# A change to a kernel

A Trainium2 kernel in raw Bass. Each change is traced through the code before it is run; then its result is given, and at the end why.

## The inputs

From the reference program:

~~~python
D_MODEL = 2048
BATCH = 1
SEQ = 256
DEPTH = 1
CHUNK = 64
QBLOCK = 128
EPS = 1e-6
MLA_HEADS = 8
MLA_NOPE = 128
MLA_ROPE = 64
MLA_V = 128
MLA_QK = MLA_NOPE + MLA_ROPE
Q_LORA = 512
KV_LORA = 256
ROPE_THETA = 10000.0
DSA_HEADS = 8
DSA_HD = 128
IDX_HEADS = 16
IDX_HD = 64
DSA_TOPK = 256
REL_BUCKETS = 32
REL_MAX_DIST = 128
PEER_HEADS = 8
PEER_NKEYS = 128
PEER_EXPERTS = PEER_NKEYS * PEER_NKEYS
PEER_DKEY = 256
PEER_TOPK = 16
MIX_WIDTH = MLA_HEADS * MLA_V + DSA_HEADS * DSA_HD
IN_SPLITS = (Q_LORA, KV_LORA, MLA_ROPE,
             DSA_HEADS * DSA_HD, DSA_HEADS * DSA_HD, DSA_HEADS * DSA_HD,
             IDX_HEADS * IDX_HD, IDX_HD, IDX_HEADS)
IN_WIDTH = sum(IN_SPLITS)
IN_OFFSETS = tuple(int(o) for o in np.cumsum(IN_SPLITS)[:-1])
kernel_name = "hybrid_mla_dsa_peer_block"
_drawn_inputs = setup_inputs
def setup_inputs(seed: int = 0) -> dict:
    key = jax.random.key(seed)
    ks = jax.random.split(key, 20)
    f32 = jnp.float32
    def nrm(k, shape, scale):
        return jax.random.normal(k, shape, f32) * scale
    def gain(k, shape):
        return 1.0 + 0.01 * jax.random.normal(k, shape, f32)
    return {
        "x": nrm(ks[0], (BATCH, SEQ, D_MODEL), 1.0),
        "g_attn": gain(ks[1], (DEPTH, D_MODEL)),
        "w_in": nrm(ks[2], (DEPTH, D_MODEL, IN_WIDTH), D_MODEL ** -0.5),
        "g_cq": gain(ks[3], (DEPTH, Q_LORA)),
        "g_ckv": gain(ks[4], (DEPTH, KV_LORA)),
        "w_uq": nrm(ks[5], (DEPTH, Q_LORA, MLA_HEADS * MLA_QK), Q_LORA ** -0.5),
        "w_ukv": nrm(ks[6], (DEPTH, KV_LORA, MLA_HEADS * (MLA_NOPE + MLA_V)), KV_LORA ** -0.5),
        "g_mla_q": gain(ks[7], (DEPTH, MLA_QK)),
        "g_mla_k": gain(ks[8], (DEPTH, MLA_QK)),
        "g_dsa_q": gain(ks[9], (DEPTH, DSA_HD)),
        "g_dsa_k": gain(ks[10], (DEPTH, DSA_HD)),
        "rel_bias": nrm(ks[11], (REL_BUCKETS, DSA_HEADS), 0.5),
        "w_o": nrm(ks[12], (DEPTH, MIX_WIDTH, D_MODEL), MIX_WIDTH ** -0.5),
        "g_ffn": gain(ks[13], (DEPTH, D_MODEL)),
        "w_pq": nrm(ks[14], (DEPTH, D_MODEL, PEER_HEADS * PEER_DKEY), D_MODEL ** -0.5),
        "sub_keys": nrm(ks[15], (DEPTH, PEER_HEADS, 2, PEER_NKEYS, PEER_DKEY // 2), (PEER_DKEY // 2) ** -0.5),
        "u_tab": nrm(ks[16], (DEPTH, PEER_EXPERTS, D_MODEL), D_MODEL ** -0.5),
        "v_tab": nrm(ks[17], (DEPTH, PEER_EXPERTS, D_MODEL), PEER_HEADS ** -0.5),
    }
def setup_inputs(seed=0):
    import zlib
    import numpy as np
    out = dict(_drawn_inputs(seed))
    spreads = {}
    factors = {'g_cq': 8.0,
     'g_ckv': 7.848,
     'g_mla_q': 8.0,
     'g_mla_k': 8.0,
     'g_dsa_q': 41.918,
     'g_dsa_k': 42.111,
     'g_ffn': 24.16,
     'rel_bias': 6.302}
    for name, (base, spread) in spreads.items():
        noise = np.random.default_rng([zlib.crc32(name.encode()), seed]).standard_normal(out[name].shape)
        drawn = base * np.exp(spread * noise) if base else spread * noise
        out[name] = __import__('jax').numpy.asarray(drawn.astype(out[name].dtype))
    for name, factor in factors.items():
        out[name] = (out[name] * factor).astype(out[name].dtype)
    return out
~~~

## The kernel

This version passes the check below. Parts that the changes do not touch are left out, as marked.

~~~python
import math
from contextlib import ExitStack
import concourse.bass as bass
import numpy as np
from concourse import mybir
def build_block(nc, io):
    F32 = mybir.dt.float32
    F32R = mybir.dt.float32r
    U32 = mybir.dt.uint32
    ALU = mybir.AluOpType
    ACT = mybir.ActivationFunctionType
    AX = mybir.AxisListType.X
    ds = bass.ds
    P = 128
    SEQ, D = io["x"].shape
    TT = SEQ // P
    KD = D // P
    IN_W = io["w_in"].shape[1]
    QL, CKV, ROPE = 512, 256, 64
    NH, NOPE, HD = 8, 128, 128
# ... lines 21 to 23 left out
    TOPK, NKEY = 16, 128
    EPS = 1e-6
    MASKED, REMOVED = -1.0e30, -3.0e38
# ... lines 27 to 29 left out
    O_VD = O_KD + NH * HD
    O_QI = O_VD + NH * HD
    O_KI = O_QI + IH * ID
# ... lines 33 to 39 stand in the diff
    B_IN = 0
    B_WO = B_IN + U_IN
    B_PQ = B_WO + U_WO
    B_U = B_PQ + U_PQ
    B_V = B_U + 2 * NKEY
    B_END = B_V + 2 * NKEY
    with ExitStack() as ctx:
        def sb(name, shape, dt=F32):
            return ctx.enter_context(nc.sbuf_tensor(name, shape, dt))
        def sem(name):
            return ctx.enter_context(nc.semaphore(name))
        acts = sb("acts", [P, NKEY * SEQ])
# ... lines 52 to 59 stand in the diff
        iota = sb("iota", [P, P])
        eps = sb("eps", [P, 1])
        gains = sb("gains", [P, 2 * KD + 10])
        slotT = sb("slotT", [P, 3, SEQ])
        early = sb("early", [P, 1536])
        stat = sb("stat", [P, 288])
        ps = ctx.enter_context(nc.psum_tensor("ps", [P, 8, 512], F32))
        G_ATTN, G_FFN, G_CQ, G_CKV, G_MQ, G_MK, G_DQ, G_DK = 0, KD, 2 * KD, 2 * KD + 4, 2 * KD + 6, 2 * KD + 7, 2 * KD + 8, 2 * KD + 9
        ckvT = early[:, 0:512].rearrange("p (k t) -> p k t", k=2)
        chunk_mask = early[:, 512:1024].rearrange("p (b s) -> p b s", b=TT)
        kpad = early[:, 1024:1280].rearrange("p (r d) -> p r d", r=2)
        rope_tab = early[:, 1280:1408].rearrange("p (f b c) -> p f b c", f=2, b=TT)
        rope_gain = early[:, 1408:1536].rearrange("p (f c) -> p f c", f=2)
# ... lines 73 to 78 stand in the diff
        A_WU = TT * IN_W
        w_uq = region(A_WU, 6144).rearrange("p (k n) -> p k n", k=4)
        w_ukv = region(A_WU + 6144, 4096).rearrange("p (k n) -> p k n", k=2)
        head_view = lambda at, n=8: region(at, n * SEQ).rearrange("p (h t) -> p h t", h=n)
# ... lines 83 to 101 left out
        probT = [proj[1][:, O_KD + 512 * i:O_KD + 512 * i + 512] for i in range(2)]
        bias_vec = region(A_WU, 512)
        xs = [region(D * b, D) for b in range(TT)]
# ... lines 105 to 123 stand in the diff
        ss_kr = stat[:, 12:14]
        ss_h = stat[:, 16:80].rearrange("p (b k h) -> p b k h", b=TT, k=4)
        rs_h = stat[:, 80:144].rearrange("p (b k h) -> p b k h", b=TT, k=4)
# ... lines 127 to 134 stand in the diff
        x_root, xn_done, xT_mm, hThi_done, hTlo_done = sem("x_root"), sem("xn_done"), sem("xT_mm"), sem("hThi_done"), sem("hTlo_done")
        proj_done = sem("proj_done")
        c_root, cn_done, cT_mm, cT_done, up_mm, up_done = sem("c_root"), sem("cn_done"), sem("cT_mm"), sem("cT_done"), sem("up_mm"), sem("up_done")
        sq_done, red_done, ss_done, h_root = sem("sq_done"), sem("red_done"), sem("ss_done"), sem("h_root")
        tok_ready, headT_mm, headT_done = sem("tok_ready"), sem("headT_mm"), sem("headT_done")
        dot_mm, relu_done, acc_done = sem("dot_mm"), sem("relu_done"), sem("acc_done")
# ... lines 141 to 147 stand in the diff
        JOBS = [(g, pr, b) for g in range(2) for pr in range(NH // 2) for b in range(TT)]
        kv_h = [kv[b].rearrange("p (h d) -> p h d", h=NH) for b in range(TT)]
        qm_h = [qm[b].rearrange("p (h d) -> p h d", h=NH) for b in range(TT)]
# ... lines 151 to 176 left out
        def width(n):
            return 512 if not isinstance(n, int) or n < N_IN - 1 else LAST_W
        @block.sync
# ... lines 180 to 186 stand in the diff
                sp.dma_start(dst, src).then_inc(raw_ready[j % NRAW], 16)
            sp.dma_start(acts[:, 0:TT * D].rearrange("p (b d) -> p b d", b=TT), io["x"].rearrange("(b p) d -> p b d", p=P)).then_inc(x_in, 16)
            sp.dma_start(ident[:, :], io["ident"]).then_inc(const_in, 16)
            sp.dma_start(eps[:, :], io["eps"]).then_inc(gain_in, 16)
            sp.dma_start(gains[:, :], io["gains"]).then_inc(gain_in, 16)
# ... lines 192 to 221 left out
        def _(pool):
# ... lines 223 to 229 left out
            pool.dma_start(io["bias_scratch"], acts[0:8, A_WU:A_WU + 512].unsqueeze(1).to_broadcast([8, P, 512])).then_inc(vec_out, 16)
            pool.wait_ge(vec_out, 16)
            for b in range(TT):
                first = SEQ - 1 - b * P
# ... lines 234 to 237 left out
            pool.wait_ge(ylo_done, len(JOBS))
            pool.dma_start(acts[:, 0:TT * D].rearrange("p (b d) -> p b d", b=TT), io["x"].rearrange("(b p) d -> p b d", p=P)).then_inc(x_back, 16)
            pool.dma_start(subk, io["sub_keys"]).then_inc(subk_in, 16)
# ... lines 241 to 247 stand in the diff
            links = [0]
            def link(*ins):
                for i in ins:
# ... lines 251 to 262 stand in the diff
            def norm_hi(first, gain):
                for k in range(KD):
                    act.wait_ge(xT_mm, first + k + 1)
                    nc.scalar.activation(hT_hi[:, k, :], ps[:, k % 8, 0:SEQ], ACT.Copy,
                                         scale=gains[:, gain + k:gain + k + 1]).then_inc(hThi_done, 1)
            act.wait_ge(x_in, 16)
            act.wait_ge(gain_in, 32)
# ... lines 270 to 282 stand in the diff
            in_block(1, 1)
            with act.Fori(1, N_IN // 2 - 1) as i:
                in_block(i * 2, 0)
                in_block(i * 2 + 1, 1)
            in_block(N_IN - 2, 0)
            in_block(N_IN - 1, 1)
            proj_out(N_IN - 1, 1)
            act.wait_ge(proj_done, N_IN)
# ... lines 291 to 323 left out
            for c in range(TT * IH // 2):
                S = P * (c // (IH // 2) + 1)
# ... lines 326 to 329 left out
            def exps(j):
                S = P * (JOBS[j][2] + 1)
                act.wait_ge(logit_done, j + 1)
                for hh in range(2):
                    part = logit[j % 2][:, hh * S:hh * S + S]
                    ins = nc.scalar.activation(part, part, ACT.Exp, bias=j_nmax[:, 2 * j + hh:2 * j + hh + 1],
                                               accum_out=j_sum[:, 2 * j + hh:2 * j + hh + 1])
                ins.then_inc(exp_done, 1)
            def probT_out(j):
                S = P * (JOBS[j][2] + 1)
# ... lines 340 to 362 left out
            def chunk_pair(i, base, out):
                for j in range(4):
                    split_hi(i * 4 + (base + j), j)
                    if j == 1 and not (isinstance(i, int) and i == 0):
                        out(i * 2 - 1, 1)
# ... lines 368 to 374 stand in the diff
                chunk_pair(i, B_PQ, queries_out)
            queries_out(15, 1)
            for g in range(8):
# ... lines 378 to 401 stand in the diff
            with act.Fori(1, NKEY // 2) as i:
                expert_pair(i)
        @block.vector
        def _(dve):
            links = [0]
            V = nc.vector
            def link(*ins):
                for i in ins:
# ... lines 410 to 418 stand in the diff
                for b in range(TT):
                    V.tensor_scalar(xn[b], xs[b], rs_x[:, b:b + 1], None, ALU.mult).then_inc(xn_done, 1)
            def norm_lo(nth, gain):
                for k in range(KD):
                    dve.wait_ge(hThi_done, nth * KD + k + 1)
                    V.scalar_tensor_tensor(hT_lo[:, k, :], ps[:, k % 8, 0:SEQ], gains[:, gain + k:gain + k + 1],
                                           hT_hi[:, k, :].bitcast(F32), ALU.mult, ALU.subtract).then_inc(hTlo_done, 1)
            link(V.memset(kpad, 0.0))
            dve.wait_ge(vec_mm, 1)
            V.tensor_copy(acts[0:8, A_WU:A_WU + 512], ps[0:8, 7, :]).then_inc(vec_ready, 1)
            norm_scale(0)
            norm_lo(0, G_ATTN)
            with dve.Fori(0, (N_IN - 1) * 2) as i:
# ... lines 432 to 438 stand in the diff
                V.tensor_scalar(proj[b][:, O_CQ:O_CQ + QL], proj[b][:, O_CQ:O_CQ + QL], rs_c[:, b:b + 1], None, ALU.mult).then_inc(cn_done, 1)
                V.tensor_scalar(proj[b][:, O_CKV:O_CKV + CKV], proj[b][:, O_CKV:O_CKV + CKV], rs_c[:, 2 + b:3 + b], None, ALU.mult).then_inc(cn_done, 1)
            for i, (src, bank, banks, b, kind) in enumerate(SQUARES):
# ... lines 442 to 444 left out
                V.tensor_reduce(ss_h[:, b, kind, :], sq, AX, ALU.add).then_inc(red_done, 1)
            dve.wait_ge(red_done, len(SQUARES))
            for b in range(TT):
                V.tensor_scalar(ss_h[:, b, 1, :], ss_h[:, b, 1, :], ss_kr[:, b:b + 1], None, ALU.add).then_inc(ss_done, 1)
# ... lines 449 to 454 left out
            for b in range(TT):
# ... lines 456 to 466 left out
                half = ROPE // 2
# ... lines 468 to 495 left out
            for c in range(TT * IH // 2):
                b, pr = c // (IH // 2), c % (IH // 2)
                S = P * (b + 1)
# ... lines 499 to 511 left out
            for b in range(TT):
                S = P * (b + 1)
# ... lines 514 to 520 left out
            def logits(j):
                g, pr, b = JOBS[j]
                S = P * (b + 1)
# ... lines 524 to 527 left out
                for hh in range(2):
                    h = 2 * pr + hh
                    add = bias[b][:, h, 0:S] if g else chunk_mask[:, b, 0:S]
# ... lines 531 to 534 left out
            def normalise(j):
                S = P * (JOBS[j][2] + 1)
                dve.wait_ge(exp_done, j + 1)
                link(V.reciprocal(j_rec[:, 2 * j:2 * j + 2], j_sum[:, 2 * j:2 * j + 2]))
                for hh in range(2):
                    part = logit[j % 2][:, hh * S:hh * S + S]
                    ins = V.tensor_scalar(part, part, j_rec[:, 2 * j + hh:2 * j + hh + 1], None, ALU.mult)
                ins.then_inc(prob_done, 1)
            def y_lo(j):
# ... lines 544 to 546 left out
                V.tensor_tensor(hT_lo[:, k:k + 2, b * P:b * P + P], ps[:, 4 + j % 2, 0:256].rearrange("p (h t) -> p h t", h=2),
                                hT_hi[:, k:k + 2, b * P:b * P + P].bitcast(F32), ALU.subtract).then_inc(ylo_done, 1)
            for step in range(len(JOBS) + 2):
                if step < len(JOBS):
                    logits(step)
                if 1 <= step <= len(JOBS):
                    normalise(step - 1)
# ... lines 554 to 560 stand in the diff
            for n in range(D // 512):
                for j in range(8):
                    split_lo(B_WO + 8 * n + j, j)
# ... lines 564 to 567 left out
            residual(D // 512 - 1)
            norm_scale(1)
            norm_lo(1, G_FFN)
# ... lines 571 to 624 stand in the diff
                    V.tensor_scalar(hot0[k], iota[:, :], slotT_flat[:, ds(g * 4 + k, 1)], slotT_flat[:, ds(g * 4 + (k + 2 * SEQ), 1)],
                                    ALU.is_equal, ALU.mult).then_inc(hot_done, 1)
            def gate(g, par):
# ... lines 628 to 645 stand in the diff
                        dve.wait_ge(ehi_done, i * 2 + (j // 2 + 1))
                        V.tensor_tensor(elo[j // 2][:, :], acts[:, ds(i * (2 * SEQ) + (j // 2) * SEQ, SEQ)], ehi[j // 2][:, :].bitcast(F32),
                                        ALU.subtract).then_inc(elo_done, 1)
                    split_lo(i * 4 + (B_V + j), j)
# ... lines 650 to 656 stand in the diff
        @block.tensor
        def _(pe):
            mm = nc.tensor.matmul
            pe.wait_ge(hot_in, 32)
            mm(ps[0:8, 7, :], acts[0:32, A_BIAS + 512:A_BIAS + 520], acts[0:32, A_BIAS:A_BIAS + 512], start=True, stop=True).then_inc(vec_mm, 1)
            def norm_transpose(nth):
                pe.wait_ge(xn_done, TT * nth + TT)
                for k in range(KD):
                    if k == 7 and nth == 0:
                        pe.wait_ge(vec_ready, 1)
                    if k >= 8:
                        pe.wait_ge(hTlo_done, nth * KD + k - 7)
                    for b in range(TT):
                        ins = nc.tensor.transpose(ps[:, k % 8, b * P:b * P + P], xn[b][:, k * P:k * P + P], ident[:, :])
                    ins.then_inc(xT_mm, 1)
# ... lines 672 to 689 stand in the diff
            with pe.Fori(1, N_IN // 2 - 1) as i:
                for par in range(2):
                    pe.wait_ge(proj_done, i * 2 + (par - 1))
                    tall_block(0, i * 2 + par, par, 512)
            for n in (N_IN - 2, N_IN - 1):
# ... lines 695 to 697 left out
            for k in range(6):
                off = O_CQ + P * k if k < 4 else O_CKV + P * (k - 4)
                for b in range(TT):
                    ins = nc.tensor.transpose(ps[:, k, b * P:b * P + P], proj[b][:, off:off + P], ident[:, :])
# ... lines 702 to 704 left out
            for g in range(14):
# ... lines 706 to 709 left out
                for k in range(ks):
                    ins = mm(ps[:, g % 8, :], src[:, k, b * P:b * P + P], w[:, k, :], start=k == 0, stop=k == ks - 1)
                ins.then_inc(up_mm, 1)
            pe.wait_ge(h_root, 4)
            for g, (srcs, dst, gain, need) in enumerate(GROUPS):
# ... lines 715 to 717 left out
                for i, src in enumerate(srcs):
                    ins = nc.tensor.transpose(ps[:, g % 8, i * P:i * P + P], src, ident[:, :])
                ins.then_inc(headT_mm, 1)
            pe.wait_ge(headT_done, len(GROUPS))
            for c in range(TT * IH // 2):
                b, pr = c // (IH // 2), c % (IH // 2)
                S = P * (b + 1)
                if c >= 2:
                    pe.wait_ge(relu_done, c - 1)
                for r in range(2):
                    ins = mm(ps[:, 6 + c % 2, r * S:r * S + S], qiT[:, pr, b * P:b * P + P], kiT[:, r, 0:S], start=True, stop=True)
                ins.then_inc(dot_mm, 1)
            def products(j):
                g, pr, b = JOBS[j]
                S = P * (b + 1)
# ... lines 733 to 735 left out
                for hh in range(2):
                    h = 2 * pr + hh
                    out = ps[:, j % 2, hh * S:hh * S + S]
                    if g == 0:
                        mm(out, qTn[:, h, t], kTn[:, h, 0:S], start=True, stop=False)
                        ins = mm(out, qTr[:, h, t], kTr[:, pr, 0:S], start=False, stop=True)
                    else:
                        ins = mm(out, qdT[:, h, t], kdT[:, h, 0:S], start=True, stop=True)
                ins.then_inc(logit_mm, 1)
            def prob_transpose(j):
# ... lines 746 to 749 left out
                for i in range(2 * (b + 1)):
                    ins = nc.tensor.transpose(ps[:, 2 + j % 2, i * P:i * P + P], logit[j % 2][:, i * P:i * P + P], ident[:, :])
                ins.then_inc(pT_mm, 1)
            def values(j):
# ... lines 754 to 757 left out
                for hh in range(2):
                    h = 2 * pr + hh
                    for s in range(b + 1):
                        v = proj[s][:, O_VD + h * HD:O_VD + h * HD + HD] if g else kv_h[s][:, h, NOPE:NOPE + HD]
                        i = hh * (b + 1) + s
                        ins = mm(ps[:, 4 + j % 2, hh * P:hh * P + P], v, probT[j % 2][:, i * P:i * P + P], start=s == 0, stop=s == b)
# ... lines 764 to 772 left out
            tall_block(B_WO, 0, 0, 512)
            tall_block(B_WO, 1, 1, 512)
            for n in (2, 3):
                pe.wait_ge(x2_done, TT * (n - 1))
# ... lines 777 to 797 stand in the diff
                wide_pair(i, B_PQ, qr_done)
            pe.wait_ge(qr_done, 16)
            pe.wait_ge(subk_in, 16)
            for g in range(8):
                b, q = g // 4, g % 4
                if g >= 4:
                    pe.wait_ge(score_done, g - 3)
                for i in range(4):
# ... lines 806 to 845 stand in the diff
            expert_pair(NKEY // 2 - 1, False, True)
    return nc
def t5_bucket_of_distance(rel):
# ... lines 849 to 852 left out
def shape_constants(seq):
    half, chunk, tiles = 32, 64, seq // 128
# ... lines 855 to 862 left out
    made = {
        "ident": np.eye(128), "iota": np.tile(np.arange(128), (128, 1)), "eps": np.full((128, 1), 1e-6),
# ... lines 865 to 867 left out
def kernel(**inputs):
# ... lines 869 to 887 left out
    io = {n[3:]: nc.dram_tensor(n, v.shape, _mybir.dt.from_np(v.dtype), kind="ExternalInput").ap() for n, v in arrays.items()}
    io["out"] = nc.dram_tensor("out_0", (seq, d), f32, kind="ExternalOutput").ap()
    io["x2_scratch"] = nc.dram_tensor("x2_scratch", (seq, d), f32, kind="Internal").ap()
    io["bias_scratch"] = nc.dram_tensor("bias_scratch", (8, 128, 512), f32, kind="Internal").ap()
# ... lines 892 to 894 left out
~~~

## The check

Each version is built for the chip and then run in the instruction-level simulator with its race detector on. The run must end, and the outputs must be finite and agree with the reference within bounds. A version can fail by a data race, a semaphore race, a deadlock, NaN or inf, wrong values, a read of memory that it has not written, or a refusal by the build. The simulator fills memory that was never written with NaN and refuses most reads of bytes that still belong to an earlier tile.

## Change 1, to the kernel above

~~~diff
--- before.py
+++ after.py
@@ -33,7 +33,8 @@
     O_WI = O_KI + ID
     assert O_WI + IH == IN_W
     UNIT = 1024
-    NRAW, NPART = 4, 2
+    PIECE = UNIT // 2
+    NRAW, NPART = 4, 4
     N_IN = -(-IN_W // 512)
     LAST_W = IN_W - 512 * (N_IN - 1)
     U_IN, U_WO, U_PQ = 8 * N_IN, 8 * (D // 512), 2 * 16
@@ -52,8 +53,8 @@
         hT_hi = sb("hT_hi", [P, KD, SEQ], F32R)
         hT_lo = sb("hT_lo", [P, KD, SEQ], F32R)
         raw = [sb(f"raw{i}", [P, UNIT]) for i in range(NRAW)]
-        whi = [sb(f"w_hi{i}", [P, UNIT], F32R) for i in range(NPART)]
-        wlo = [sb(f"w_lo{i}", [P, UNIT], F32R) for i in range(NPART)]
+        whi = [sb(f"w_hi{i}", [P, PIECE], F32R) for i in range(NPART)]
+        wlo = [sb(f"w_lo{i}", [P, PIECE], F32R) for i in range(NPART)]
         ehi = [sb(f"e_hi{i}", [P, SEQ], F32R) for i in range(2)]
         elo = [sb(f"e_lo{i}", [P, SEQ], F32R) for i in range(2)]
         ident = sb("ident", [P, P])
@@ -73,6 +74,7 @@
         krot = early[:, 0:512]
         hot1 = [early[:, 128 * i:128 * i + 128] for i in range(4)]
         hot0 = [early[:, 512 + 128 * i:512 + 128 * i + 128] for i in range(4)]
+        gelu_buf = [early[:, 1024 + SEQ * i:1024 + SEQ * i + SEQ] for i in range(2)]
         def region(at, n):
             return acts[:, at:at + n]
         proj = [region(b * IN_W, IN_W) for b in range(TT)]
@@ -105,19 +107,18 @@
         xn = [region(TT * D + D * b, D) for b in range(TT)]
         qr = region(2 * TT * D, 16 * SEQ).rearrange("p (c t) -> p c t", c=16)
         subk = region(2 * TT * D + 16 * SEQ, 16 * NKEY).rearrange("p (c n) -> p c n", c=16)
-        A_TK = 20480
-        cand = region(A_TK, 2048)
-        pick = region(A_TK + 2048, 2048)
-        top_v = region(A_TK + 4096, 256).rearrange("p (c j) -> p c j", c=16)
-        top_iu = region(A_TK + 4352, 256).bitcast(U32).rearrange("p (c j) -> p c j", c=16)
-        top_i = region(A_TK + 4608, 256).rearrange("p (c j) -> p c j", c=16)
-        c_v = region(A_TK + 4864, 128).rearrange("p (h j) -> p h j", h=NH)
-        c_iu = region(A_TK + 4992, 128).bitcast(U32).rearrange("p (h j) -> p h j", h=NH)
-        c_digit_u = region(A_TK + 5120, 256).bitcast(U32).rearrange("p (f h j) -> p f h j", f=2, h=NH)
-        c_digit = region(A_TK + 5376, 256).rearrange("p (f h j) -> p f h j", f=2, h=NH)
-        slot = region(A_TK + 5632, 384).rearrange("p (f s) -> p f s", f=3)
-        gate_sum = region(A_TK + 6016, 16)
-        score = [region(A_TK + 8192 + 2048 * b, 2048).rearrange("p (c n) -> p c n", c=16) for b in range(TT)]
+        A_SCORE = NKEY * SEQ - TT * 2048
+        A_TK = A_SCORE - 2560
+        score = [region(A_SCORE + 2048 * b, 2048).rearrange("p (c n) -> p c n", c=16) for b in range(TT)]
+        A_SLOT = A_TK
+        slot = region(A_SLOT, 3 * SEQ).rearrange("p (f s) -> p f s", f=3)
+        h_score = region(A_TK + 768, 256).rearrange("p (f n) -> p f n", f=2)
+        cand = region(A_TK + 1024, 256)
+        pick = region(A_TK + 1280, 512).rearrange("p (f k j) -> p f k j", f=2, k=TOPK)
+        pair16 = lambda at: region(A_TK + 1792 + at, 32).rearrange("p (f j) -> p f j", f=2)
+        top_v, top_iu, top_i, c_digit_u, c_digit = pair16(0), pair16(32).bitcast(U32), pair16(64), pair16(96).bitcast(U32), pair16(128)
+        c_v, c_iu = region(A_TK + 1952, 16), region(A_TK + 1968, 16).bitcast(U32)
+        gate_sum = region(A_TK + 1984, 32).rearrange("p (f j) -> p f j", f=2)
         acts_e = acts[:, :].rearrange("p (e t) -> p e t", t=SEQ)
         ss_x, rs_x = stat[:, 0:2], stat[:, 2:4]
         ss_c, rs_c = stat[:, 4:8], stat[:, 8:12]
@@ -127,8 +128,9 @@
         j_max, j_nmax = stat[:, 144:176], stat[:, 176:208]
         j_sum, j_rec = stat[:, 208:240], stat[:, 240:272]
         top8 = stat[:, 272:280]
+        carrier = stat[:, 280:281]
         raw_ready = [sem(f"raw_ready{i}") for i in range(NRAW)]
-        hi_done, lo_done, unit_used = sem("hi_done"), sem("lo_done"), sem("unit_used")
+        hi_done, lo_done, piece_used = sem("hi_done"), sem("lo_done"), sem("piece_used")
         x_in, const_in, gain_in, mask_in, wu_in = sem("x_in"), sem("const_in"), sem("gain_in"), sem("mask_in"), sem("wu_in")
         hot_in, vec_mm, vec_ready, vec_out, bias_in = sem("hot_in"), sem("vec_mm"), sem("vec_ready"), sem("vec_out"), sem("bias_in")
         x_back, subk_in, x2_done, x2_stored, x2_back = sem("x_back"), sem("subk_in"), sem("x2_done"), sem("x2_stored"), sem("x2_back")
@@ -141,7 +143,8 @@
         logit_mm, logit_done, exp_done, prob_done = sem("logit_mm"), sem("logit_done"), sem("exp_done"), sem("prob_done")
         pT_mm, pT_done, y_mm, yhi_done, ylo_done = sem("pT_mm"), sem("pT_done"), sem("y_mm"), sem("yhi_done"), sem("ylo_done")
         qr_done, score_mm, score_done = sem("qr_done"), sem("score_mm"), sem("score_done")
-        cmax_done, cexp_done, slot_done, slotT_mm, slotT_done = sem("cmax_done"), sem("cexp_done"), sem("slot_done"), sem("slotT_mm"), sem("slotT_done")
+        head_step, slot_ready, cexp_done, slot_done = sem("head_step"), sem("slot_ready"), sem("cexp_done"), sem("slot_done")
+        slotT_mm, slotT_done, ones_set, applied = sem("slotT_mm"), sem("slotT_done"), sem("ones_set"), sem("applied")
         gelu_done, hot_done, gate_mm, gated = sem("gelu_done"), sem("hot_done"), sem("gate_mm"), sem("gated")
         ehi_done, elo_done, out_ready, out_sent = sem("ehi_done"), sem("elo_done"), sem("out_ready"), sem("out_sent")
         dve_chain, act_chain = sem("dve_chain"), sem("act_chain")
@@ -180,7 +183,7 @@
         def _(sp):
             def load(u, j, src):
                 if not (isinstance(u, int) and u < NRAW):
-                    sp.wait_ge(lo_done, u - (NRAW - 1))
+                    sp.wait_ge(lo_done, u * 2 - 2 * (NRAW - 1))
                 dst = raw[j % NRAW][:, 0:src.free_size()]
                 if len(src.shape) == 3:
                     dst = dst.rearrange("p (k n) -> p k n", k=src.shape[1])
@@ -241,7 +244,14 @@
             pool.wait_ge(x2_done, 8)
             pool.dma_start(io["x2_scratch"].rearrange("(b p) d -> p b d", p=P), acts[:, 0:TT * D].rearrange("p (b d) -> p b d", b=TT)).then_inc(x2_stored, 16)
             pool.wait_ge(x2_stored, 16)
-            pool.wait_ge(unit_used, B_V + 4 * TT * D // SEQ)
+            half = NKEY * SEQ // 2
+            pool.memset(region(half, A_TK - half), 1.0).then_inc(ones_set, 1)
+            pool.wait_ge(slot_ready, NH)
+            pool.memset(region(A_SCORE, 2048), 1.0).then_inc(ones_set, 1)
+            pool.wait_ge(slotT_mm, TT)
+            pool.memset(region(A_TK, 2560), 1.0)
+            pool.memset(region(A_SCORE + 2048, 2048), 1.0).then_inc(ones_set, 1)
+            pool.wait_ge(piece_used, 2 * B_V + 4 * (TT * D // SEQ))
             pool.dma_start(acts[:, 0:TT * D].rearrange("p (b d) -> p b d", b=TT), io["x2_scratch"].rearrange("(b p) d -> p b d", p=P)).then_inc(x2_back, 16)
         @block.scalar
         def _(act):
@@ -251,12 +261,12 @@
                     i.then_inc(act_chain, 1)
                 links[0] += len(ins)
                 act.wait_ge(act_chain, links[0])
-            def split_hi(u, j, w=UNIT):
-                fill = u // NRAW if isinstance(u, int) else None
+            def split_hi(u, j, w=PIECE):
                 act.wait_ge(raw_ready[j % NRAW], (u - j % NRAW) * (16 // NRAW) + 16)
-                if not (isinstance(u, int) and u < NPART):
-                    act.wait_ge(unit_used, u - (NPART - 1))
-                nc.scalar.activation(whi[j % NPART][:, 0:w], raw[j % NRAW][:, 0:w], ACT.Copy).then_inc(hi_done, 1)
+                for half in range(2):
+                    if not (isinstance(u, int) and 2 * u + half < NPART):
+                        act.wait_ge(piece_used, u * 2 + (half + 1 - NPART))
+                    nc.scalar.activation(whi[(2 * j + half) % NPART][:, 0:w], raw[j % NRAW][:, half * w:half * w + w], ACT.Copy).then_inc(hi_done, 1)
             def norm_root():
                 link(*[nc.scalar.activation(xn[b], xs[b], ACT.Square, accum_out=ss_x[:, b:b + 1]) for b in range(TT)])
                 nc.scalar.activation(rs_x, ss_x, ACT.Sqrt, bias=eps[:, :], scale=1.0 / D).then_inc(x_root, 1)
@@ -270,13 +280,13 @@
             norm_root()
             norm_hi(0, G_ATTN)
             def proj_out(n, par):
-                act.wait_ge(unit_used, n * 8 + 8)
+                act.wait_ge(piece_used, n * 16 + 16)
                 for b in range(TT):
                     ins = nc.scalar.activation(acts[:, ds(n * 512 + b * IN_W, width(n))], ps[:, 2 * par + b, 0:width(n)], ACT.Copy)
                 ins.then_inc(proj_done, 1)
             def in_block(n, par):
                 for j in range(8):
-                    split_hi(n * 8 + j, j, 2 * width(n))
+                    split_hi(n * 8 + j, j, width(n))
                     if j == 1 and not (isinstance(n, int) and n == 0):
                         proj_out(n - 1, 1 - par)
             in_block(0, 0)
@@ -368,7 +378,7 @@
                     if j == 3:
                         out(i * 2, 0)
             def queries_out(c, par):
-                act.wait_ge(unit_used, c * 2 + (B_PQ + 2))
+                act.wait_ge(piece_used, c * 4 + (2 * B_PQ + 4))
                 nc.scalar.activation(acts[:, ds(c * SEQ + 2 * TT * D, SEQ)], ps[:, par, 0:SEQ], ACT.Copy).then_inc(qr_done, 1)
             chunk_pair(0, B_PQ, queries_out)
             with act.Fori(1, U_PQ // 4) as i:
@@ -378,24 +388,42 @@
                 b, q = g // 4, g % 4
                 act.wait_ge(score_mm, g + 1)
                 nc.scalar.activation(score[b][:, 4 * q:4 * q + 4, :], ps[:, 2 + g % 4, :].rearrange("p (c n) -> p c n", c=4), ACT.Copy).then_inc(score_done, 1)
-            for b in range(TT):
-                act.wait_ge(cmax_done, b + 1)
-                nc.scalar.activation(slot[:, 2, :], slot[:, 2, :], ACT.Exp).then_inc(cexp_done, 1)
             act.wait_ge(x2_stored, 16)
-            act.wait_ge(slotT_mm, TT)
             def gelu(c, par):
-                act.wait_ge(unit_used, c * 2 + (B_U + 2))
+                act.wait_ge(piece_used, c * 4 + (2 * B_U + 4))
                 nc.scalar.activation(acts[:, ds(c * SEQ, SEQ)], ps[:, par, 0:SEQ], ACT.Gelu).then_inc(gelu_done, 1)
             chunk_pair(0, B_U, gelu)
-            with act.Fori(1, NKEY // 2) as i:
+            with act.Fori(1, NKEY // 4) as i:
                 chunk_pair(i, B_U, gelu)
-            gelu(NKEY - 1, 1)
+            gelu(NKEY // 2 - 1, 1)
+            act.wait_ge(slot_ready, 2 * NH)
+            nc.scalar.activation(slot[:, 2, :], slot[:, 2, :], ACT.Exp).then_inc(cexp_done, 1)
+            def gelu_beside(c, par):
+                act.wait_ge(piece_used, c * 4 + (2 * B_U + 4))
+                act.wait_ge(applied, c - (NKEY // 2 + 1))
+                nc.scalar.activation(gelu_buf[par], ps[:, par, 0:SEQ], ACT.Gelu).then_inc(gelu_done, 1)
+            def second_half(i, first):
+                for j in range(4):
+                    split_hi(i * 4 + (B_U + j), j)
+                    if j == 1 and not first:
+                        gelu_beside(i * 2 - 1, 1)
+                    if j == 3:
+                        if first:
+                            act.wait_ge(piece_used, 2 * NKEY + 2 * B_U + 4)
+                            nc.scalar.activation(gelu_buf[0], ps[:, 0, 0:SEQ], ACT.Gelu).then_inc(gelu_done, 1)
+                        else:
+                            gelu_beside(i * 2, 0)
+            second_half(NKEY // 4, True)
+            with act.Fori(NKEY // 4 + 1, NKEY // 2) as i:
+                second_half(i, False)
+            gelu_beside(NKEY - 1, 1)
             act.wait_ge(gated, SEQ // 4)
+            act.wait_ge(applied, NKEY // 2)
             def expert_pair(i):
                 for j in range(4):
                     if j % 2 == 0:
                         if not (isinstance(i, int) and i == 0):
-                            act.wait_ge(unit_used, i * 4 + (B_V + j - 2))
+                            act.wait_ge(piece_used, i * 8 + (2 * B_V + 2 * j - 4))
                         nc.scalar.activation(ehi[j // 2][:, :], acts[:, ds(i * (2 * SEQ) + (j // 2) * SEQ, SEQ)], ACT.Copy).then_inc(ehi_done, 1)
                     split_hi(i * 4 + (B_V + j), j)
             expert_pair(0)
@@ -410,9 +438,12 @@
                     i.then_inc(dve_chain, 1)
                 links[0] += len(ins)
                 dve.wait_ge(dve_chain, links[0])
-            def split_lo(u, j, w=UNIT):
-                dve.wait_ge(hi_done, u + 1)
-                V.tensor_tensor(wlo[j % NPART][:, 0:w], raw[j % NRAW][:, 0:w], whi[j % NPART][:, 0:w].bitcast(F32), ALU.subtract).then_inc(lo_done, 1)
+            def split_lo(u, j, w=PIECE):
+                for half in range(2):
+                    dve.wait_ge(hi_done, u * 2 + (half + 1))
+                    slot_no = (2 * j + half) % NPART
+                    V.tensor_tensor(wlo[slot_no][:, 0:w], raw[j % NRAW][:, half * w:half * w + w], whi[slot_no][:, 0:w].bitcast(F32),
+                                    ALU.subtract).then_inc(lo_done, 1)
             def norm_scale(nth):
                 dve.wait_ge(x_root, nth + 1)
                 link(V.reciprocal(rs_x, rs_x))
@@ -432,7 +463,7 @@
                 for j in range(4):
                     split_lo(i * 4 + j, j)
             for j in range(8):
-                split_lo(8 * (N_IN - 1) + j, j, 2 * LAST_W)
+                split_lo(8 * (N_IN - 1) + j, j, LAST_W)
             dve.wait_ge(c_root, 2)
             link(V.reciprocal(rs_c, rs_c))
             for b in range(TT):
@@ -554,7 +585,7 @@
                 if step >= 2:
                     y_lo(step - 2)
             def residual(n):
-                dve.wait_ge(unit_used, B_WO + 8 * n + 8)
+                dve.wait_ge(piece_used, 2 * B_WO + 16 * n + 16)
                 for b in range(TT):
                     cols = xs[b][:, n * 512:n * 512 + 512]
                     V.tensor_tensor(cols, ps[:, 2 * (n % 2) + b, :], cols, ALU.add).then_inc(x2_done, 1)
@@ -571,54 +602,63 @@
             with dve.Fori(0, U_PQ // 4) as i:
                 for j in range(4):
                     split_lo(i * 4 + (B_PQ + j), j)
-            for b in range(TT):
-                for g in range(4):
-                    dve.wait_ge(score_done, 4 * b + g + 1)
-                sc = score[b]
-                link(*[V.max(top_v[:, c, 0:8], sc[:, c, :]) for c in range(16)])
-                link(*[V.max_index(top_iu[:, c, 0:8], top_v[:, c, 0:8], sc[:, c, :]) for c in range(16)])
-                link(*[V.match_replace(sc[:, c, :], top_v[:, c, 0:8], sc[:, c, :], REMOVED) for c in range(16)])
-                link(*[V.max(top_v[:, c, 8:16], sc[:, c, :]) for c in range(16)])
-                link(*[V.max_index(top_iu[:, c, 8:16], top_v[:, c, 8:16], sc[:, c, :]) for c in range(16)])
-                halves = top_v.rearrange("p (h f) j -> p h f j", f=2)
-                link(V.tensor_copy(top_i, top_iu),
-                     V.tensor_tensor(cand.rearrange("p (h i j) -> p h i j", h=NH, i=TOPK),
-                                     halves[:, :, 0, :].unsqueeze(3).to_broadcast([P, NH, TOPK, TOPK]),
-                                     halves[:, :, 1, :].unsqueeze(2).to_broadcast([P, NH, TOPK, TOPK]), ALU.add))
-                pairs = [cand[:, 256 * h:256 * h + 256] for h in range(NH)]
-                link(*[V.max(c_v[:, h, 0:8], pairs[h]) for h in range(NH)])
-                link(*[V.max_index(c_iu[:, h, 0:8], c_v[:, h, 0:8], pairs[h]) for h in range(NH)])
-                link(*[V.match_replace(pairs[h], c_v[:, h, 0:8], pairs[h], REMOVED) for h in range(NH)])
-                link(*[V.max(c_v[:, h, 8:16], pairs[h]) for h in range(NH)])
-                link(*[V.max_index(c_iu[:, h, 8:16], c_v[:, h, 8:16], pairs[h]) for h in range(NH)])
-                if b:
-                    dve.wait_ge(slotT_mm, b)
-                link(V.tensor_scalar(c_digit_u[:, 0], c_iu, 4, None, ALU.logical_shift_right),
-                     V.tensor_scalar(c_digit_u[:, 1], c_iu, 15, None, ALU.bitwise_and))
-                link(V.tensor_copy(c_digit, c_digit_u))
-                V.tensor_tensor(slot[:, 2, :].rearrange("p (h j) -> p h j", h=NH), c_v, c_v[:, :, 0:1].to_broadcast([P, NH, TOPK]), ALU.subtract).then_inc(cmax_done, 1)
-                pick4 = pick.rearrange("p (h k j) -> p h k j", h=NH, k=TOPK)
-                keys = top_i.rearrange("p (h f) j -> p h f j", f=2)
+            dve.wait_ge(score_done, 8)
+            steps = 15
+            with dve.Fori(0, TT * NH) as i:
+                count = [0]
+                def step(*ins):
+                    ins[-1].then_inc(head_step, 1)
+                    count[0] += 1
+                    dve.wait_ge(head_step, i * steps + count[0])
+                    V.memset(carrier, 0.0)
+                def split(j):
+                    split_lo(i * 8 + (B_U + j), j)
+                halves = [h_score[:, f, :] for f in range(2)]
+                split(0)
+                step(V.tensor_copy(h_score, acts[:, ds(i * 256 + A_SCORE, 256)].rearrange("p (f n) -> p f n", f=2)))
+                step(*[V.max(top_v[:, f, 0:8], halves[f]) for f in range(2)])
+                split(1)
+                step(*[V.max_index(top_iu[:, f, 0:8], top_v[:, f, 0:8], halves[f]) for f in range(2)],
+                     *[V.match_replace(halves[f], top_v[:, f, 0:8], halves[f], REMOVED) for f in range(2)])
+                step(*[V.max(top_v[:, f, 8:16], halves[f]) for f in range(2)])
+                split(2)
+                step(*[V.max_index(top_iu[:, f, 8:16], top_v[:, f, 8:16], halves[f]) for f in range(2)])
+                step(V.tensor_copy(top_i, top_iu),
+                     V.tensor_tensor(cand.rearrange("p (i j) -> p i j", i=TOPK), top_v[:, 0, :].unsqueeze(2).to_broadcast([P, TOPK, TOPK]),
+                                     top_v[:, 1, :].unsqueeze(1).to_broadcast([P, TOPK, TOPK]), ALU.add))
+                split(3)
+                step(V.max(c_v[:, 0:8], cand))
+                step(V.max_index(c_iu[:, 0:8], c_v[:, 0:8], cand), V.match_replace(cand, c_v[:, 0:8], cand, REMOVED))
+                split(4)
+                step(V.max(c_v[:, 8:16], cand))
+                step(V.max_index(c_iu[:, 8:16], c_v[:, 8:16], cand))
+                split(5)
+                step(V.tensor_scalar(c_digit_u[:, 0, :], c_iu, 4, None, ALU.logical_shift_right),
+                     V.tensor_scalar(c_digit_u[:, 1, :], c_iu, 15, None, ALU.bitwise_and))
+                step(V.tensor_copy(c_digit, c_digit_u))
+                split(6)
+                step(V.tensor_tensor(pick, c_digit.unsqueeze(3).to_broadcast([P, 2, TOPK, TOPK]),
+                                     iota[:, 0:TOPK].unsqueeze(1).unsqueeze(1).to_broadcast([P, 2, TOPK, TOPK]), ALU.is_equal))
+                step(V.tensor_tensor(pick, pick, top_i.unsqueeze(2).to_broadcast([P, 2, TOPK, TOPK]), ALU.mult))
+                split(7)
                 for f in range(2):
-                    link(V.tensor_tensor(pick4, c_digit[:, f].unsqueeze(3).to_broadcast([P, NH, TOPK, TOPK]),
-                                         iota[:, 0:TOPK].unsqueeze(1).unsqueeze(1).to_broadcast([P, NH, TOPK, TOPK]), ALU.is_equal))
-                    link(V.tensor_tensor(pick4, pick4, keys[:, :, f, :].unsqueeze(2).to_broadcast([P, NH, TOPK, TOPK]), ALU.mult))
-                    link(V.tensor_reduce(slot[:, f, :], pick.rearrange("p (s j) -> p s j", j=TOPK), AX, ALU.add))
-                dve.wait_ge(cexp_done, b + 1)
-                gates = slot[:, 2, :].rearrange("p (h j) -> p h j", h=NH)
-                link(V.tensor_reduce(gate_sum[:, 0:NH], gates, AX, ALU.add))
-                link(V.reciprocal(gate_sum[:, NH:2 * NH], gate_sum[:, 0:NH]))
-                V.tensor_tensor(gates, gates, gate_sum[:, NH:2 * NH].unsqueeze(2).to_broadcast([P, NH, TOPK]), ALU.mult).then_inc(slot_done, 1)
+                    V.tensor_reduce(acts[:, ds(i * TOPK + (A_SLOT + f * SEQ), TOPK)], pick[:, f], AX, ALU.add)
+                V.tensor_scalar(acts[:, ds(i * TOPK + (A_SLOT + 2 * SEQ), TOPK)], c_v, c_v[:, 0:1], None, ALU.subtract).then_inc(slot_ready, 1)
+                step(V.tensor_copy(top8, c_v[:, 0:8]))
+                assert count[0] == steps
+            dve.wait_ge(cexp_done, 1)
+            gates = slot[:, 2, :].rearrange("p (h j) -> p h j", j=TOPK)
+            link(V.tensor_reduce(gate_sum[:, 0, :], gates, AX, ALU.add))
+            link(V.reciprocal(gate_sum[:, 1, :], gate_sum[:, 0, :]))
+            V.tensor_tensor(gates, gates, gate_sum[:, 1, :].unsqueeze(2).to_broadcast([P, TT * NH, TOPK]), ALU.mult).then_inc(slot_done, 1)
             for b in range(TT):
                 dve.wait_ge(slotT_mm, b + 1)
                 V.tensor_copy(slotT[:, :, b * P:b * P + P], ps[:, 6 + b, 0:384].rearrange("p (f t) -> p f t", f=3)).then_inc(slotT_done, 1)
             dve.wait_ge(slotT_done, TT)
-            with dve.Fori(0, NKEY // 2) as i:
-                for j in range(4):
-                    split_lo(i * 4 + (B_U + j), j)
+            dve.wait_ge(ones_set, 3)
+            slotT_flat = slotT[:, :, :].rearrange("p f t -> p (f t)")
             def hots(g):
                 for k in range(4):
-                    t = g * 4 + k
                     if not (isinstance(g, int) and g == 0):
                         dve.wait_ge(gate_mm, g * 4 + (k - 3))
                     V.tensor_scalar(hot1[k], iota[:, :], slotT_flat[:, ds(g * 4 + (k + SEQ), 1)], None, ALU.is_equal)
@@ -628,18 +668,34 @@
                 dve.wait_ge(gate_mm, g * 4 + 4)
                 a = acts_e[:, :, ds(g * 4, 4)].rearrange("p e t -> p t e")
                 V.tensor_tensor(a, a, ps[:, 2 + par, :].rearrange("p (t e) -> p t e", t=4), ALU.mult).then_inc(gated, 1)
-            slotT_flat = slotT[:, :, :].rearrange("p f t -> p (f t)")
-            dve.wait_ge(gelu_done, NKEY)
-            hots(0)
-            hots(1)
-            gate(0, 0)
-            with dve.Fori(1, SEQ // 8) as i:
-                hots(i * 2)
-                gate(i * 2 - 1, 1)
-                hots(i * 2 + 1)
-                gate(i * 2, 0)
+            def apply(c, par, g, groups):
+                dve.wait_ge(gelu_done, c + 1)
+                dve.wait_ge(gated, groups)
+                col = acts[:, ds(c * SEQ, SEQ)]
+                V.tensor_tensor(col, col, gelu_buf[par], ALU.mult).then_inc(applied, 1)
+            def second_half(i, first):
+                g = i * 2 - NKEY // 2
+                split_lo(i * 4 + B_U, 0)
+                hots(g)
+                split_lo(i * 4 + (B_U + 1), 1)
+                if not first:
+                    gate(g - 1, 1)
+                    apply(i * 2 - 1, 1, g, g)
+                split_lo(i * 4 + (B_U + 2), 2)
+                hots(g + 1)
+                split_lo(i * 4 + (B_U + 3), 3)
+                if not first:
+                    dve.wait_ge(applied, g)
+                gate(g, 0)
+                apply(i * 2, 0, g, g + 1)
+            dve.wait_ge(gelu_done, NKEY // 2)
+            second_half(NKEY // 4, True)
+            with dve.Fori(NKEY // 4 + 1, NKEY // 2) as i:
+                second_half(i, False)
             gate(SEQ // 4 - 1, 1)
+            apply(NKEY - 1, 1, None, SEQ // 4)
             dve.wait_ge(gated, SEQ // 4)
+            dve.wait_ge(applied, NKEY // 2)
             def expert_pair(i):
                 for j in range(4):
                     if j % 2 == 0:
@@ -650,7 +706,7 @@
             with dve.Fori(0, NKEY // 2) as i:
                 expert_pair(i)
             dve.wait_ge(x2_back, 16)
-            dve.wait_ge(unit_used, B_END)
+            dve.wait_ge(piece_used, 2 * B_END)
             for g in range(8):
                 b, n = g // 4, g % 4
                 V.tensor_tensor(xn[b][:, n * 512:n * 512 + 512], ps[:, g, :], xs[b][:, n * 512:n * 512 + 512], ALU.add).then_inc(out_ready, 1)
@@ -672,18 +728,15 @@
             pe.wait_ge(const_in, 16)
             norm_transpose(0)
             def tall_block(base, n, par, w):
-                for j in range(8):
-                    pe.wait_ge(lo_done, n * 8 + (base + j + 1))
-                    for kk in range(2):
-                        k = 2 * j + kk
-                        rows = slice(kk * w, kk * w + w)
-                        for b in range(TT):
-                            out = ps[:, 2 * par + b, 0:w]
-                            t = slice(b * P, b * P + P)
-                            mm(out, hT_hi[:, k, t], whi[j % NPART][:, rows], start=k == 0, stop=False)
-                            mm(out, hT_hi[:, k, t], wlo[j % NPART][:, rows], start=False, stop=False)
-                            ins = mm(out, hT_lo[:, k, t], whi[j % NPART][:, rows], start=False, stop=k == KD - 1)
-                    ins.then_inc(unit_used, 1)
+                for k in range(KD):
+                    pe.wait_ge(lo_done, n * 16 + (2 * base + k + 1))
+                    for b in range(TT):
+                        out = ps[:, 2 * par + b, 0:w]
+                        t = slice(b * P, b * P + P)
+                        mm(out, hT_hi[:, k, t], whi[k % NPART][:, 0:w], start=k == 0, stop=False)
+                        mm(out, hT_hi[:, k, t], wlo[k % NPART][:, 0:w], start=False, stop=False)
+                        ins = mm(out, hT_lo[:, k, t], whi[k % NPART][:, 0:w], start=False, stop=k == KD - 1)
+                    ins.then_inc(piece_used, 1)
             pe.wait_ge(hTlo_done, KD)
             tall_block(0, 0, 0, 512)
             tall_block(0, 1, 1, 512)
@@ -777,21 +830,22 @@
                 tall_block(B_WO, n, n % 2, 512)
             pe.wait_ge(x2_done, 8)
             norm_transpose(1)
+            def wide_piece(i, base, j, c):
+                pe.wait_ge(lo_done, i * 8 + (2 * base + j + 1))
+                for kk in range(4):
+                    k = 4 * (j % 4) + kk
+                    w = slice(kk * P, kk * P + P)
+                    out = ps[:, c, 0:SEQ]
+                    mm(out, whi[j % NPART][:, w], hT_hi[:, k, :], start=k == 0, stop=False)
+                    mm(out, whi[j % NPART][:, w], hT_lo[:, k, :], start=False, stop=False)
+                    ins = mm(out, wlo[j % NPART][:, w], hT_hi[:, k, :], start=False, stop=k == KD - 1)
+                ins.then_inc(piece_used, 1)
             def wide_pair(i, base, out_done):
                 for c in range(2):
                     if not (isinstance(i, int) and i == 0):
                         pe.wait_ge(out_done, i * 2 + (c - 1))
-                    for half in range(2):
-                        j = 2 * c + half
-                        pe.wait_ge(lo_done, i * 4 + (base + j + 1))
-                        for kk in range(8):
-                            k = 8 * half + kk
-                            w = slice(kk * P, kk * P + P)
-                            out = ps[:, c, 0:SEQ]
-                            mm(out, whi[half][:, w], hT_hi[:, k, :], start=k == 0, stop=False)
-                            mm(out, whi[half][:, w], hT_lo[:, k, :], start=False, stop=False)
-                            ins = mm(out, wlo[half][:, w], hT_hi[:, k, :], start=False, stop=k == KD - 1)
-                        ins.then_inc(unit_used, 1)
+                    for j in range(4):
+                        wide_piece(i, base, 4 * c + j, c)
             pe.wait_ge(hTlo_done, 2 * KD)
             wide_pair(0, B_PQ, qr_done)
             with pe.Fori(1, U_PQ // 4) as i:
@@ -806,40 +860,44 @@
                     c = 4 * q + i
                     ins = mm(ps[:, 2 + g % 4, i * P:i * P + P], qr[:, c, b * P:b * P + P], subk[:, c, :], start=True, stop=True)
                 ins.then_inc(score_mm, 1)
+            wide_pair(0, B_U, gelu_done)
+            with pe.Fori(1, NKEY // 4) as i:
+                wide_pair(i, B_U, gelu_done)
+            pe.wait_ge(slot_done, 1)
             for b in range(TT):
-                pe.wait_ge(slot_done, b + 1)
                 for f in range(3):
-                    ins = nc.tensor.transpose(ps[:, 6 + b, f * P:f * P + P], slot[:, f, :], ident[:, :])
+                    ins = nc.tensor.transpose(ps[:, 6 + b, f * P:f * P + P], slot[:, f, b * P:b * P + P], ident[:, :])
                 ins.then_inc(slotT_mm, 1)
-            wide_pair(0, B_U, gelu_done)
-            with pe.Fori(1, NKEY // 2) as i:
-                wide_pair(i, B_U, gelu_done)
-            def gate_pair(i):
-                for q in range(2):
-                    if not (isinstance(i, int) and i == 0):
-                        pe.wait_ge(gated, i * 2 + (q - 1))
-                    for k in range(4):
-                        pe.wait_ge(hot_done, i * 8 + (4 * q + k + 1))
-                        mm(ps[:, 2 + q, k * P:k * P + P], hot1[k], hot0[k], start=True, stop=True).then_inc(gate_mm, 1)
-            gate_pair(0)
-            with pe.Fori(1, SEQ // 8) as i:
-                gate_pair(i)
+            def gate_group(g, q, first):
+                if not first:
+                    pe.wait_ge(gated, g - 1)
+                for k in range(4):
+                    pe.wait_ge(hot_done, g * 4 + (k + 1))
+                    mm(ps[:, 2 + q, k * P:k * P + P], hot1[k], hot0[k], start=True, stop=True).then_inc(gate_mm, 1)
+            def second_half(i, first):
+                for c in range(2):
+                    pe.wait_ge(gelu_done, i * 2 + (c - 1))
+                    for j in range(4):
+                        wide_piece(i, B_U, 4 * c + j, c)
+                        if j == 2:
+                            gate_group(i * 2 + (c - NKEY // 2), c, first)
+            second_half(NKEY // 4, True)
+            with pe.Fori(NKEY // 4 + 1, NKEY // 2) as i:
+                second_half(i, False)
+            pe.wait_ge(gated, SEQ // 4)
             def expert_pair(i, first, last):
                 for c in range(2):
                     pe.wait_ge(elo_done, i * 2 + (c + 1))
-                    for half in range(2):
-                        pe.wait_ge(lo_done, i * 4 + (B_V + 2 * c + half + 1))
+                    for q in range(4):
+                        pe.wait_ge(lo_done, i * 8 + (2 * B_V + 4 * c + q + 1))
                         start, stop = first and c == 0, last and c == 1
                         for b in range(TT):
                             t = slice(b * P, b * P + P)
-                            for q in range(2):
-                                out, cols = ps[:, 4 * b + 2 * half + q, :], slice(512 * q, 512 * q + 512)
-                                mm(out, ehi[c][:, t], whi[half][:, cols], start=start, stop=False)
-                                mm(out, ehi[c][:, t], wlo[half][:, cols], start=False, stop=False)
-                            for q in range(2):
-                                out, cols = ps[:, 4 * b + 2 * half + q, :], slice(512 * q, 512 * q + 512)
-                                ins = mm(out, elo[c][:, t], whi[half][:, cols], start=False, stop=stop)
-                        ins.then_inc(unit_used, 1)
+                            out = ps[:, 4 * b + q, :]
+                            mm(out, ehi[c][:, t], whi[q][:, :], start=start, stop=False)
+                            mm(out, ehi[c][:, t], wlo[q][:, :], start=False, stop=False)
+                            ins = mm(out, elo[c][:, t], whi[q][:, :], start=False, stop=stop)
+                        ins.then_inc(piece_used, 1)
             expert_pair(0, True, False)
             with pe.Fori(1, NKEY // 2 - 1) as i:
                 expert_pair(i, False, False)
~~~

### Trace

1. The hunks in order:
 - Constants: PIECE=512, NPART=4. `whi`/`wlo` go from 2x1024 to 4x512, the same bytes.
 - `gelu_buf` is early[1024:1536]. Scratch is rebuilt around A_SCORE and A_TK; `carrier` is stat[280:281].
 - Semaphores: `unit_used` becomes `piece_used`. New: `head_step`, `slot_ready`, `ones_set`, `applied`.
 - SP load waits on two pieces per unit. Pool gains memsets of 1.0.
 - ACT: split_hi by halves, gelu split into two phases, a single Exp.
 - DVE: split_lo by halves, a per-head top-k loop mixed with splits, `apply`, `second_half`.
 - PE: tall_block per k, `wide_piece`, `gate_group` inside the second half, expert pieces.

2. Scratch sizes. NKEY*SEQ=32768, A_SCORE=28672, A_TK=26112. slot takes offsets 0..768, h_score to 1024, cand to 1280, pick to 1792, five pair16 blocks to 1952, c_v to 1968, c_iu to 1984, gate_sum to 2016, all under 2560. gelu_buf sits above hot1/hot0, which end at early 1024. None of these overlap one another.

3. Unit to piece counts. N_IN=10, so U_IN=80, B_WO=80, B_PQ=112, B_U=144, B_V=400. SP reuses a raw slot at `u * 2 - 2 * (NRAW - 1)`: u=4 needs lo_done 2, both halves of unit 0. split_hi waits `u * 2 + (half + 1 - NPART)`: piece 4 needs 1, the release of piece 0. tall_block takes one k per piece, `whi[k % NPART]`; the final block's width of 400 matches `half*w`. The expert ehi wait at i=1, j=0 is 2*B_V+4, which is pair 0's c=0. These agree.

4. Are the ones written over live data? The first memset covers 16384..26112. qr and subk end at 14336, and the first 64 gelu columns end at 16384. Pool first waits x2_done 8 and x2_stored. The second memset takes 28672..30720 after slot_ready 8, when heads 0..7 have been copied out. The third pair follows slotT_mm 2, when both transposes have read slot. `dve.wait_ge(ones_set, 3)` precedes every use, so each byte of columns 64..127 has its 1.0 first.

5. Head loop. The steps number copy 1, max 2, index/replace 3, max 4, index 5, copy/cand 6, max 7, index/replace 8, max 9, index 10, digits 11, copy 12, pick 13, mult 14, top8 15, agreeing with `steps = 15`. Head i=8 reads 30720, score[1], and writes slot at 128, matching `slot[:, f, b * P:...]`. Units are i*8+B_U, 128 in all, matching 64 chunks. Step 3 puts match_replace behind max_index on the same bytes: a write after a read on one engine, not a read of fresh data. The Vector queue is strict FIFO, and the DRAIN delays the next start until the pipe empties, so the earlier read has finished.

6. Could the second half deadlock? At i=32 DVE does split 0, hots(0), split 1, split 2. PE takes pieces 0..2, then group 0 with hot_done 4, then piece 3. hots(1) waits gate_mm up to 4, which group 0 meets. Split 3 gives piece 6, then group 1 runs. gate(0) needs gate_mm 4; apply(64) needs gelu_done 65, which ACT gives after four pieces. At i=33, hots(2) needs gate_mm 8 and gate(1) the same; gelu(65) needs the end of i=32; apply(65) needs gelu_done 66. Nothing circles. The last trip, i=63, has the same shape.

7. Reuse of gelu_buf: ACT waits `applied, c - (NKEY // 2 + 1)`. For c=66 that is 1, so chunk 64 has been applied before buffer 0 is rewritten. Banks: chunks use 0 and 1, gates 2 and 3; gate_group waits `gated, g - 1`, so group 2 waits for gate 0 to have read bank 2. Both are ordered.

8. DVE against itself. `apply` reads and rewrites column c over all 256 tokens: `V.tensor_tensor(col, col, gelu_buf[par], ALU.mult)`. `gate` reads and rewrites every column at four tokens: `V.tensor_tensor(a, a, ps[...], ALU.mult)`. They share bytes: column c, tokens 4g..4g+3. What orders each pair?
 - gate then apply: `dve.wait_ge(gated, groups)`. apply(64) waits 1, apply(65) waits 2, apply(66) waits 3. Covered.
 - apply(2i-1) then gate(g,0): `dve.wait_ge(applied, g)`. At i=33, g=2 and two applies must be complete. Covered.
 - apply(2i-2) then gate(g-1,1) in the following trip: no wait on `applied` is printed before that gate.

9. Does another wait cover that last pair? Take apply(64), then at i=33 split 0, hots(2), split 1, gate(1,1).
 - hots(2) and gate(1) wait gate_mm up to 8. Group 1 depends on hots(1), issued before apply(64).
 - split 0 and split 1 wait hi_done for pieces 0..3 of i=33. ACT wrote those after piece_used up to piece 7 of i=32, whose lo came from split 3, also before apply(64). The SP reload behind them needs lo_done of units of i=32 only.
 - ACT's first wait that demands applied 1 is gelu(66), at j=3 of i=33. Its result reaches DVE only after gate(1).
 So none of these waits proves that apply(64) has landed; several Vector instructions merely stand between.

10. The loop's end is plainer. The last trip, i=63, finishes with apply(126). The next Vector instruction is `gate(SEQ // 4 - 1, 1)`, preceded only by its wait on gate_mm 256. Group 63 depends on hots(63), issued before apply(126). gate(63) reads column 126 at tokens 252..255, the last four elements that apply(126) writes. The Trainium skill's Vector page states that DRAIN does not make a same-engine read after write safe, and that the tail of a tile just written is read stale when no semaphore lies between. The later `dve.wait_ge(applied, NKEY // 2)` comes after the read.

11. Remaining places. slotT is waited for by slotT_done 2 before hots. PE transposes wait slot_done 1. PE waits `gated, SEQ // 4` before experts overwrite the gate banks, and ACT waits both gated 64 and applied 64 before it reads the columns. Each closes.

12. The one open fault is the unsynchronised DVE read after write on acts, from apply(2i-2) to the odd gate; it arises in program text on every schedule. The first pair met is apply(64) with gate(1), and the tightest is apply(126) with gate(63). Arithmetic, space and progress otherwise hold. The forecast is a report by the race detector on acts in the second half of the U phase. The remaining doubt is whether the detector counts pairs on one engine.

Verdict before the run: it fails with a data race (chance of passing: 20 in 100).

### Result

The version failed with a data race.

~~~text
RaceCondition: Single-core race (core 0)
READ(acts) without proper synchronization with prior op WRITE(acts) which is DVE instruction #1554, but this READ is only synchronized with DVE instructions through #1553.
Prior Instruction I-3004 : DVE TensorTensor wait:S[gated]>=1 out=[dt.float32@acts_set+16384:[[32768, 128], [1, 256]]] in=[dt.float32@acts_set+16384:[[32768, 128], [1, 256]], dt.float32@early_set+1024:[[1536, 128], [1, 256]]] op=AluOpType.mult  update:S[applied]++1
Current Instruction I-3137 : DVE TensorTensor out=[dt.float32@acts_set:R[DVE_tmp_3140][[32768, 128], [1, 4], [256, 128]]] in=[dt.float32@acts_set:R[DVE_tmp_3140][[32768, 128], [1, 4], [256, 128]], dt.float32@ps_set+1536:[[4096, 128], [1, 512]]] op=AluOpType.mult  update:S[gated]++1
~~~

## Trying a fix

Steps 8 to 10 found this. I-3004, waiting `gated` >= 1 at acts+16384, is apply(64); I-3137, reading ps+1536 (bank 3), is gate(1,1), synchronized only through #1553. Each odd gate needs every earlier apply counted: g - 1 in the trip, 63 after the loop.

~~~diff
--- before.py
+++ after.py
@@ -680,4 +680,5 @@
                 split_lo(i * 4 + (B_U + 1), 1)
                 if not first:
+                    dve.wait_ge(applied, g - 1)
                     gate(g - 1, 1)
                     apply(i * 2 - 1, 1, g, g)
@@ -693,4 +694,5 @@
             with dve.Fori(NKEY // 4 + 1, NKEY // 2) as i:
                 second_half(i, False)
+            dve.wait_ge(applied, NKEY // 2 - 1)
             gate(SEQ // 4 - 1, 1)
             apply(NKEY - 1, 1, None, SEQ // 4)
~~~

At trip i=33, g is 2 and exactly one apply has been issued, so the wait asks for 1; after the loop chunks 64 to 126 give 63. Only Vector increments `applied`, and each counted apply stands earlier in its queue, so neither wait can block. Even gates already wait for g. The remaining risk is another fault later in the run, in the second half or the expert phase, which the stop at I-3137 hid; the printed counts there agree. Chance of passing: 87 in 100.

The patched version passed the check.

The patched version passed the check and was not run on a chip. The patch cures the fault: each added wait asks only for the applies that precede its gate. The forecast's "Even gates already wait for g" fails for gate(0, 0): its trip has `first` true and skips the wait, and no apply precedes it.

## Why change 1 failed

The deciding rule is that a Vector read of bytes that an earlier Vector instruction wrote needs between them an explicit drain or a wait that can pass only once that write is complete; the message reports such a read without one, and the Trainium skill's Vector page states that DRAIN does not make a same-engine read after write safe. Before the change no `apply` existed: `gelu_done` reached NKEY before any gate, and the gates took disjoint tokens. Chip harm is unclear: 12 Vector instructions stand between the reported pair, and that page measured one as enough; gate(63) reaches column 126 only after 126 other elements.

The trace in hindsight. Steps 8 to 10 decided it, and step 12 named the reported pair as the first one met. Step 5 is false in "the DRAIN delays the next start until the pipe empties, so the earlier read has finished". The Vector page says a next operation that is not held starts earlier, and `match_replace` after `max_index` keeps the same start quadrants, so it is not held. The check reported nothing on that pair. The result settles step 12's doubt: the detector does count pairs on one engine. The second pair, apply(126) with gate(63), is closed in the patched version by `dve.wait_ge(applied, NKEY // 2 - 1)`.

To carry over. A Vector instruction that reads bytes an earlier Vector instruction wrote needs an explicit drain between them, or a wait that can pass only once that write is complete, on the write's own semaphore or on one ordered after it. When in-place updates over crossing slices are interleaved, check each ordered pair in both directions, across loop trips and at the loop exit.
